# A change to a kernel

A Trainium2 kernel in raw Bass. Each change is traced through the code before it is run; then its result is given, and at the end why.

## The inputs

From the reference program:

~~~python
D_MODEL = 1024
BATCH = 1
SEQ = 512
DEPTH = 1
DEC_BATCH = 8
DEC_SEQ = 1
PAST_LEN = 2048
PAGE_SIZE = 128
D_MIX = 2 * D_MODEL
D_ATTN = D_MIX // 2
D_SSM = D_MIX - D_ATTN
MLA_HEADS = 8
QK_NOPE = 128
QK_ROPE = 64
V_HEAD = D_ATTN // MLA_HEADS
Q_RANK = 384
KV_RANK = 256
ROPE_THETA = 10000.0
SOFTMAX_SCALE = (QK_NOPE + QK_ROPE) ** -0.5
SSD_HEADDIM = 64
SSD_HEADS = D_SSM // SSD_HEADDIM
SSD_GROUPS = 2
HEADS_PER_GROUP = SSD_HEADS // SSD_GROUPS
D_STATE = 128
CONV_W = 4
CONV_DIM = D_SSM + 2 * SSD_GROUPS * D_STATE
CHUNK = 128
Q_BLOCK = 128
EPS = 1e-6
NEG_BIG = -1e30
SPLIT_POINTS = (Q_RANK,
                Q_RANK + KV_RANK,
                Q_RANK + KV_RANK + QK_ROPE,
                Q_RANK + KV_RANK + QK_ROPE + D_ATTN,
                Q_RANK + KV_RANK + QK_ROPE + D_ATTN + D_SSM,
                Q_RANK + KV_RANK + QK_ROPE + D_ATTN + D_SSM + CONV_DIM)
D_IN_PROJ = SPLIT_POINTS[-1] + SSD_HEADS
kernel_name = 'hymba_mla_ssd_decode_step'
~~~

The reference program's inputs, by name, type and shape:

~~~text
x_prompt: float32 [1, 512, 1024]
x_sample: float32 [8, 1, 1024]
cache_ckv: float32 [1, 160, 128, 256]
cache_krope: float32 [1, 160, 128, 64]
state_conv: float32 [1, 8, 3, 1536]
state_ssm: float32 [1, 8, 16, 64, 128]
page_table: int32 [8, 16]
norm_pre: float32 [1, 1024]
w_in: float32 [1, 1024, 4304]
q_a_norm: float32 [1, 384]
w_q_b: float32 [1, 384, 1536]
kv_a_norm: float32 [1, 256]
w_uk: float32 [1, 256, 8, 128]
w_uv: float32 [1, 256, 8, 128]
conv_w: float32 [1, 4, 1536]
conv_b: float32 [1, 1536]
dt_bias: float32 [1, 16]
a_log: float32 [1, 16]
d_skip: float32 [1, 16]
ssm_norm: float32 [1, 1024]
w_out: float32 [1, 2048, 1024]
norm_post: float32 [1, 1024]
~~~

## The kernel

This version passes the check below. Parts that the changes do not touch are left out, as marked.

~~~python
import concourse.bass as bass
from concourse import mybir
from contextlib import ExitStack
F = mybir.dt.float32
R = mybir.dt.float32r
I32 = mybir.dt.int32
ALU = mybir.AluOpType
ACT = mybir.ActivationFunctionType
AX = mybir.AxisListType
P = 128
D = 1024
NT, NB = 512, 8
# ... lines 13 to 17 left out
SH, HD, GR, NS = 16, 64, 2, 128
CH, NCH = 128, 4
XT = 12
# ... lines 21 to 26 left out
TILES = ([("qa", k) for k in range(3)] + [("c", k) for k in range(2)] + [("kd", 0)]
         + [("z", k) for k in range(4)] + [("x", k) for k in range(XT)] + [("z", k) for k in range(4, 16)])
# ... lines 29 to 32 left out
for _it in ITEMS:
    UNIT0.append(_u)
    _u += {"in": 2, "qb": 4, "out": _it[3] if _it[0] == "out" else 0}[_it[0]]
UNIT0.append(_u)
NIN_UNITS = UNIT0[NIN]
NSTEP = 2 * NPAGE
SLOT = [divmod(16 * 19 + 3 + 32 * n // 3, 16) for n in range(NSTEP)]
VSLOT = [divmod(min(16 * 19 + 32 * (n + 1) // 3 + 10, 16 * NIN - 1), 16) for n in range(NSTEP - 1)]
C_PRE, C_QA, C_KV, C_CW, C_CB, C_D, C_SN, C_PN = 0, 8, 11, 13, 61, 73, 81, 89
NCOL = 97
M_ID, M_ONE, M_TRI, M_MQ, M_ML = range(5)
T_E0, T_E1, T_RQ, T_RK = range(4)
NORM_TILES = [8, 3, 2, 4, 4, 16]
NORM_WIDTH = [D, QR, KVR, 512, 512, D]
SQ0 = [sum(NORM_TILES[:i]) for i in range(7)]
SUMS = [3, 2, 1, 0, 0, 12]
SUM0 = [sum(SUMS[:i]) for i in range(7)]
INV0 = [0, 2, 4, 6, 7, 8]
SHARE = 5
LAST = ((0, 4), (4, 7), (7, 8))
NOUT = 16
TOT0 = [0, 2, 4, 6, 6, 7]
RING = [("k", 0), ("k", 1)]
for _h in range(H):
    RING += [("t", _h, 0), ("t", _h, 1)] + ([("k", _h + 2)] if _h + 2 < H else []) + [("t", _h, 2), ("t", _h, 3)]
    RING += [("sum", _h // 2 - 1)] if _h in (3, 5) else []
RING_AT = {use: n for n, use in enumerate(RING)}
SLOT_QUADS = {1: {3: 0}, 2: {3: 1}, 3: {3: 2}, 4: {3: 3}, 5: {1: 4, 3: 5}, 6: {1: 6, 3: 7}, 7: {1: 8, 3: 9}}
ITEM_QUADS = {NIN + 2 * n: 10 + n for n in range(6)}
FIRST_NEEDS = {(NIN, 0): 13, (NIN, 6): 14, (NIN, 7): 15, (NIN + 1, 7): 16}
GROUP_SCALE = {4: (0, 1), 5: (2, 3), 6: (4, 5), 7: (6, 7)}
SSM_HIGH = {5: (0, 1), 6: (2, 3), 7: (4, 5, 6, 7)}
SSM_LOW = {5: (0, 1), 6: (2, 3), 7: (4, 5), 8: (6, 7)}
(X_KR, X_DT, X_AC, X_ACT, X_CK, X_RQ, X_QL, X_SELF) = (1, 2, 3, 4, 5, 6, 10, 11)
ZT = {}
XI = {}
for _i, _it in enumerate(ITEMS[:NIN]):
    if _it[0] == "in" and TILES[_it[1]][0] in "zx":
        (ZT if TILES[_it[1]][0] == "z" else XI)[TILES[_it[1]][1]] = _i
TB = TT * 4
A_, B_, C_, D_, K_ = 0, 16 * TB, 32 * TB, 44 * TB, 56 * TB
F_ = K_ + 4 * TB
G_ = F_ + 24576
H_ = G_ + 36864
def build(nc, a):
    ctx = ExitStack()
    BASE = (nc.sbuf_base + 63) // 64 * 64
    def at(name, shape, dt, off):
        return nc.alloc_sbuf_tensor_at(name, shape, dt, offset=BASE + off).ap()
    def sem(name):
        return ctx.enter_context(nc.semaphore(name))
    xw_hi = at("xw_hi", [P, KD, TT], R, A_)
    xw_lo = at("xw_lo", [P, KD, TT], R, A_ + 8 * TB)
    xdt = at("xdt", [P, NCH, D], F, A_)
    st = at("st", [P, NCH, D], F, A_ + 16384)
# ... lines 88 to 102 left out
    aexp = at("aexp", [P, SH], F, B_ + 11 * TB + 704)
    w_ukT = at("w_ukT", [P, H, KVR], F, B_ + 12 * TB)
    xbc = at("xbc", [P, XT, TT], F, C_)
# ... lines 106 to 113 left out
    q = at("q", [P, XT, TT], F, D_)
# ... lines 115 to 124 left out
    v = at("v", [P, NCH, H * VH], F, F_)
    pt = at("pt", [P, 1280], F, F_ + 16384)
    ea = at("ea", [P, 2, NT - CH], F, F_ + 21504)
    page = at("page", [P, 4, 4, 576], F, G_)
    dec = ([at(f"dec{k}", [P, NT], F, G_ + 24576 + 2048 * k) for k in range(4)]
           + [at("dec4", [P, NT], F, H_), at("dec5", [P, NT], F, H_ + 5 * TB)])
    cbt = at("cbt", [P, GR, NT], F, G_ + 16384)
    btok = at("btok", [P, NCH, GR, NS], F, G_ + 20480)
    stS = at("stS", [P, XT, 3, NB], F, H_ + TB)
    cvs = at("cvs", [P, 2, XT, NB], F, H_ + 5 * TB + 1024)
    kn = at("kn", [P, 2, NT], F, G_ + 10240)
    pr = at("pr", [P, 2, 1280], F, G_)
    w_uv = [at(f"w_uv{s}", [P, 2, 512], F, G_ + 4096 * s) for s in range(2)]
    w_uk = at("w_uk", [P, 2, 2, NOPE], F, G_ + 14336)
    xres_g = at("xres_g", [P, 7, TT], F, G_)
    r_pre = at("r_pre", [P, TT], F, H_)
    xres_u = at("xres_u", [P, TT], F, H_ + TB)
    u = [at("u0", [P, TT], F, H_ + TB), at("u1", [P, TT], F, H_ + 2 * TB)]
    sq = [at("sq0", [P, TT], F, H_ + 3 * TB), at("sq1", [P, TT], F, H_ + 4 * TB)]
    xdte = [at("xdte0", [P, 512], F, H_ + 3 * TB), at("xdte1", [P, 512], F, H_ + 4 * TB)]
    sqs = at("sqs", [P, TT], F, H_ + 5 * TB)
    psm = at("psm", [P, 2, P], F, H_ + 3 * TB)
    ptb = at("ptb", [P, 2, P], F, H_ + 4 * TB)
    o_lat = at("o_lat", [P, KVR], F, H_ + 5 * TB)
    o = H_ + 6 * TB
# ... lines 150 to 156 stand in the diff
        for s in shape[1:]:
            n *= s
        small[name] = at(name, shape, F, o)
        if name == "cm":
            CM_ = o
        if name == "qlp":
            dxs = at("dxs", [P, 2, 8, NB], F, o)
        if name == "ckbc":
            yt = at("yt", [P, NT], F, o)
            prod = at("prod", [P, 4, NS], F, o)
        if name == "olT":
            gacc = at("gacc", [P, NT], F, o)
        if name == "qru":
            ys = at("ys", [P, 8, NB], F, o)
            gs = at("gs", [P, 8, NB], F, o + 256)
            gq = at("gq", [P, 8, NB], F, o + 512)
            zs = at("zs", [P, 8, NB], F, o + 512)
            gsum = at("gsum", [P, GR, NB], F, o + 768)
        o += (n + 31) // 32 * 32
    ptab = at("ptab", [1, NB * NPAGE], I32, o)
# ... lines 177 to 183 stand in the diff
    def col(c):
        return cols[:, c:c + 1]
    pm = ctx.enter_context(nc.psum_tensor("pm", [P, 4, 512], F))
    px = ctx.enter_context(nc.psum_tensor("px", [P, 4, 512], F))
    ac_dram = nc.dram_tensor("ac_dram", [NCH, SH, CH], F, kind="Internal").ap()
    ds_dram = nc.dram_tensor("ds_dram", [2, SH, NB], F, kind="Internal").ap()
    bc_dram = nc.dram_tensor("bc_dram", [4 * NB, NS], F, kind="Internal").ap()
    s_const = sem("const_loaded")
    s_x = [sem(f"x_loaded{k}") for k in range(4)]
    s_wl = [sem(f"w_loaded{s}") for s in range(4)]
    s_uk = sem("w_ukT_loaded")
    s_pt = sem("page_table_loaded")
    s_pl = [sem(f"page_loaded{s}") for s in range(4)]
    s_out = sem("stored")
    s_acd, s_dsd, s_bcd = sem("acum_in_dram"), sem("dts_in_dram"), sem("bc_in_dram")
    s_dx, s_sts = sem("dx_loaded"), sem("conv_state_loaded")
    s_ea, s_bcs = [sem(f"ea_loaded{s}") for s in range(2)], [sem(f"bcs_loaded{s}") for s in range(2)]
# ... lines 201 to 209 stand in the diff
    a_qhi, a_dt, a_silu, a_tap = sem("qn_hi_done"), sem("dt_exp_done"), sem("silu_done"), sem("conv_tap_done")
    a_prob, a_ptb, a_zs = sem("sample_prob_done"), sem("ptb_copied"), sem("z_silu_done")
    a_cvs, a_bct, a_cp, a_dx = sem("conv_sample_silu"), sem("bc_t_copied"), sem("b_cb_copied"), sem("dx_exp_done")
    a_ea, a_dec, a_h, a_mhi = sem("ea_done"), sem("decay_done"), sem("state_decayed"), sem("mix_hi_done")
    a_v, a_p, a_ring = sem("v_copied"), sem("probs_done"), sem("ring_read")
    v_xlo, v_wlo, v_r, v_ev = sem("xw_lo_done"), sem("w_lo_done"), sem("norm_factor_done"), sem("projection_out")
    v_sqb, v_fs = sem("square_part_summed"), sem("qa_out_scaled")
    v_wpart = sem("first_w_lo_parts")
    v_order, v_aux, v_qa, v_qlo, v_ck = sem("vector_order"), sem("aux_read"), sem("qa_scaled"), sem("qn_lo_done"), sem("ckv_done")
    v_rq, v_dt, v_conv, v_smx, v_ol = (sem("q_rope_done"), sem("dt_steps"), sem("conv_done"), sem("sample_max_done"),
                                       sem("o_lat_read"))
    v_cs, v_xdt, v_st, v_dm, v_y = sem("conv_sample_done"), sem("xdt_done"), sem("states_done"), sem("decay_cb_done"), sem("y_done")
    v_dot = sem("sample_dots_done")
    a_shi, v_h, v_dx = sem("ssm_hi_done"), sem("sample_states_done"), sem("sample_dx_done")
    v_mlo, v_zs, a_zh = sem("mix_lo_done"), sem("sample_gated_copied"), sem("sample_gated_high")
    v_os, v_m, v_rs, v_mix, v_fin = sem("o_sample_gated"), sem("max_done"), sem("row_sum_done"), sem("attn_gated"), sem("y_out_done")
    g_init, g_sq, g_last = sem("pool_init"), sem("squares_used"), sem("xlast_saved")
    g_acm, g_n, g_gate, g_order = sem("acum_masked"), sem("probs_normed"), sem("ssm_gated"), sem("pool_order")
    p_acc, p_half, p_ss, p_aux = sem("acc_full"), sem("out_first_half_used"), sem("square_totals"), sem("aux_full")
    p_sc, p_tr, p_pv, p_pn = sem("page_scored"), sem("prob_transposed"), sem("o_lat_transposed"), sem("page_values_done")
    v_upd = sem("o_lat_updated")
    v_scaled, g_scaled, g_fin = sem("out_scaled"), sem("last_out_scaled"), sem("last_out_done")
    p_tot, g_xe, v_gs, v_sn = sem("group_total"), sem("x_to_end_done"), sem("sample_gated"), sem("sample_normed")
# ... lines 233 to 244 left out
    def quads(s, b):
        return [SLOT_QUADS[s][b]] if b in SLOT_QUADS.get(s, ()) else []
# ... lines 247 to 260 left out
    def _(sp):
# ... lines 262 to 297 left out
        for i in range(NIN):
# ... lines 299 to 302 left out
            if i == 15:
                sp.wait_ge(v_dt, 5)
# ... lines 305 to 307 left out
            if i == 31:
                sp.wait_ge(a_silu, XT)
# ... lines 310 to 317 left out
        def load_acb(h):
            if h >= 6:
                sp.wait_ge(p_y, (h - 6) // 2 + 1)
            sp.dma_start(dec[h % 6].rearrange("p (c l) -> p c l", c=NCH),
                         ac_dram[:, h, :].partition_broadcast(P)).then_inc(s_acb[h % 6], 16)
        def load_ea(t):
            if t >= 2:
                sp.wait_ge(v_y, t - 1)
            for hh in range(2):
                sp.dma_start(ea[64 * hh:64 * hh + 64, t % 2, :].rearrange("p (c l) -> p c l", c=NCH - 1),
                             ac_dram[1:NCH, 2 * t + hh, :].partition_broadcast(64)).then_inc(s_ea[t % 2], 16)
# ... lines 329 to 340 left out
        def store_state(b):
            sp.wait_ge(v_h, 8 * b + 8)
            sp.dma_start(a["o_ssms"][b], hring[b]).then_inc(s_hs0 if b < 2 else s_hst, 16)
# ... lines 344 to 367 left out
        sp.wait_ge(g_last, XT)
        sp.dma_start(a["o_xlast"], xlast).then_inc(s_out, 16)
# ... lines 370 to 372 left out
        sp.wait_ge(v_st, 2 * NCH)
        sp.dma_start(a["o_ssm"], st[:, NCH - 1, :]).then_inc(s_ssm, 16)
# ... lines 375 to 377 left out
        sp.wait_ge(p_st, 2 * NCH)
# ... lines 379 to 400 left out
        sp.wait_ge(s_hs0, 32)
# ... lines 402 to 439 left out
    def _(act):
# ... lines 441 to 454 left out
        def square(inst, j, src):
# ... lines 456 to 459 left out
            if inst in (3, 4):
                t = n - SQ0[3]
                act.wait_ge(p_st, 2 * NCH)
# ... lines 463 to 478 left out
        def out_root(h):
            act.wait_ge(p_ss, 7 + h)
            act.activation(r_pre[:, halves[h]], px[:, h, 0:HALF], ACT.Sqrt, bias=epsc, scale=1.0 / D).then_inc(a_rt, 1)
        def root(inst, dst):
            for h in range(2):
                act.wait_ge(p_ss, (2 * inst if inst < 5 else 6) + h + 1)
                act.activation(dst[:, halves[h]], px[:, h, 0:HALF], ACT.Sqrt, bias=epsc, scale=1.0 / NORM_WIDTH[inst])\
                   .then_inc(a_rt, 1)
        def group_root(g, dst):
            act.wait_ge(p_ring, RING_AT["sum", g] + 1)
            act.activation(dst[:, 0:NT], pm[:, bank(("sum", g)), :], ACT.Sqrt, bias=epsc, scale=1.0 / NORM_WIDTH[3 + g])\
               .then_inc(a_ring, 1)
        def tap(t):
# ... lines 492 to 494 left out
            act.activation(u[t % 2][:, 0:NT], xbc[:, t, 0:NT], ACT.Copy, scale=col(C_CW + 4 * t + 3)).then_inc(a_tap, 1)
        def silu_x(t):
            act.wait_ge(v_conv, t + 1)
            act.wait_ge(g_last, t + 1)
            act.activation(xbc[:, t, 0:NT], u[t % 2][:, 0:NT], ACT.Silu, bias=col(C_CB + t)).then_inc(a_silu, 1)
# ... lines 500 to 507 left out
        def sample_exp(n):
            g, p = n // NPAGE, n % NPAGE
            act.wait_ge(v_smx, n + 1)
            act.activation(alpha[:, n:n + 1], nmh[:, g, p:p + 1], ACT.Exp, bias=nmh[:, g, p + 1:p + 2], scale=-1.0)\
# ... lines 512 to 514 left out
            act.activation(psm[:, n % 2, :], px[:, n % 2, 0:P], ACT.Exp, bias=nmh[:, g, p + 1:p + 2],
# ... lines 516 to 519 left out
        def x_high(k):
            act.wait_ge(s_x[k // 2], 16)
            act.activation(xw_hi[:, k, :], xraw[:, k, :], ACT.Copy, scale=col(C_PRE + k)).then_inc(a_xhi, 1)
# ... lines 523 to 539 left out
        for i in range(NIN):
# ... lines 541 to 557 left out
            if i == 6:
                root(2, r_kv)
                for k in range(3):
                    act.wait_ge(v_qa, k + 1)
                    act.activation(qn_hi[:, k, :], first[:, k, :], ACT.Copy, scale=col(C_QA + k)).then_inc(a_qhi, 1)
            if i == 10:
                act.wait_ge(v_dt, 1)
                act.activation(dtw[:, 3, :], dtw[:, 2, :], ACT.Exp).then_inc(a_dt, 1)
                act.wait_ge(s_rows, 16)
                act.activation(aexp, rows[:, 1, :], ACT.Exp).then_inc(a_dt, 1)
            if i == 11:
                act.wait_ge(s_const, 16)
                act.activation(mask_r, cm[:, M_MQ, :], ACT.Copy).then_inc(a_mask, 1)
                act.wait_ge(a_mask, 1)
                act.activation(ident_r, cm[:, M_ID, :], ACT.Copy).then_inc(a_mask, 1)
            if i == 12:
                act.wait_ge(v_dt, 4)
                act.activation(dtw[:, 3, 0:64], dtw[:, 1, 0:64], ACT.Exp).then_inc(a_dt, 1)
                act.activation(ealast, dtw[:, 2, 0:64], ACT.Exp).then_inc(a_dt, 1)
            if i == 17:
                for t in range(4):
                    silu_z(t)
            for t in range(1, XT + 2, 2):
                if i == XI[1] + t:
                    for k in (t - 3, t - 2):
                        if k >= 0:
                            silu_x(k)
                if i == XI[1] + t + 1:
                    for k in (t - 1, t):
                        if k < XT:
                            tap(k)
            if i in (ZT[7] + 1, ZT[11] + 1):
                for t in range(4, 8) if i == ZT[7] + 1 else range(8, 12):
                    silu_z(t)
                if i == ZT[11] + 1:
                    act.wait_ge(v_cs, 1)
                    act.wait_ge(g_last, XT)
                    act.activation(xbc[:, 0:8, NT:TT], cvs[:, 0, 0:8], ACT.Silu).then_inc(a_cvs, 1)
# ... lines 596 to 603 stand in the diff
            for t in range(4 * (n % 2), 4 * (n % 2) + 4):
                act.activation(hring[b][:, t, :], hring[b][:, t, :], ACT.Copy, scale=dxs[:, 1, t, b:b + 1]).then_inc(a_h, 1)
        def gated_square(t):
            act.wait_ge(g_gate, t + 1)
            square(3 + t // 4, t % 4, xbc[:, t, 0:NT])
        def exp_ea(t):
            act.wait_ge(s_ea[t % 2], 32 * (t // 2 + 1))
            act.activation(ea[:, t % 2, :], ea[:, t % 2, :], ACT.Exp).then_inc(a_ea, 1)
        def copy_v(n):
            act.wait_ge(p_v, n + 1)
            act.activation(v[:, n % 4, 512 * (n // 4):512 * (n // 4) + 512], pm[:, 2 + n % 2, :], ACT.Copy).then_inc(a_v, 1)
        def copy_k(h):
            act.wait_ge(p_ring, RING_AT["k", h] + 1)
            if h >= 2:
                act.wait_ge(p_s, 4 * (h - 1))
            act.activation(kn[:, h % 2, :], pm[:, bank(("k", h)), :], ACT.Copy).then_inc(a_ring, 1)
        def exps(h, b):
            n_ = 4 * h + b
            act.wait_ge(v_m, n_ + 1)
            if h >= 2:
                act.wait_ge(p_ring, RING_AT["t", h - 2, 3] + 1)
            i0, n, k = poff(b), P * (b + 1), 4 * (h % 2) + b
            act.activation(pr[:, h % 2, i0:i0 + n], px[:, n_ % 3, 0:n], ACT.Exp, bias=nmx[:, k:k + 1], accum_out=rsum[:, k:k + 1])\
               .then_inc(a_p, 1)
# ... lines 628 to 636 left out
        def ssm_high(t):
            act.wait_ge(g_gm, t + 1)
            act.activation(mix_hi[:, 8 + t, 0:NT], xbc[:, t, 0:NT], ACT.Copy, scale=col(C_SN + t)).then_inc(a_shi, 1)
# ... lines 640 to 654 left out
        act.activation(dxs[:, 1], dxs[:, 1], ACT.Exp).then_inc(a_dx, 1)
        copy_k(0)
        copy_k(1)
        for s in range(-1, H):
            h = s + 1
            for b in range(4):
                if h < H:
                    exps(h, b)
                if s >= 0 and b >= 2:
                    copy_pt(s, b - 2)
                if b == 1 and 1 <= s <= 4:
                    gated_square(2 * s - 2)
            if s < 0:
                act.wait_ge(v_zs, 1)
                act.activation(mix_hi[:, 0:H, NT:TT], zs, ACT.Copy).then_inc(a_zh, 1)
                decays(5)
                continue
            if s:
                mix_high(s - 1)
            if 1 <= s <= 3:
                exp_ea(2 * s)
                decays(4 * s + 2)
            if s + 2 < H:
                copy_k(s + 2)
            if 1 <= s <= 3:
                decays(4 * s + 3)
            copy_pt(s, 2)
            copy_pt(s, 3)
            for b in range(4):
                for n in quads(s + 1, b):
                    state_decay(n)
            if 1 <= s <= 4:
                gated_square(2 * s - 1)
            if 1 <= s <= 3:
                exp_ea(2 * s + 1)
            if 1 <= s <= 2:
                decays(4 * s + 4)
                decays(4 * s + 5)
            for t in SSM_HIGH.get(s, ()):
                ssm_high(t)
            if s in (3, 5):
                group_root(s // 2 - 1, (r_pre, sqs)[s // 2 - 1])
            if s in (5, 6):
                hi(NIN + s - 5)
        mix_high(H - 1)
        hi(NIN + 2)
        for i in range(NIN, len(ITEMS)):
            if i + 3 < len(ITEMS):
                hi(i + 3)
            for n in item_quads(i):
                state_decay(n)
            if ITEMS[i][3] == 1:
                act.wait_ge(p_acc, UNIT0[i + 1])
                out_square((i - NIN) // 2)
            if i == NIN + NOUT - 1:
                act.wait_ge(p_tot, 1)
                act.activation(r_pre[:, 0:GR * NB], px[:, 0, 0:GR * NB], ACT.Sqrt, bias=epsc, scale=1.0 / 512).then_inc(a_rt, 1)
# ... lines 712 to 717 left out
    def _(dve):
# ... lines 719 to 758 left out
        def rope_k():
# ... lines 760 to 768 left out
            link(dve.tensor_tensor(krz[0][0:64, :], sq[0][0:64, :], sq[1][0:64, :], ALU.add))
            link(dve.tensor_tensor(krz[1][64:128, :], sq[0][64:128, :], sq[1][64:128, :], ALU.add))
        def rope_q(r):
# ... lines 772 to 779 left out
            dve.tensor_tensor(q[:, 8 + r, :], q[:, 8 + r, :], sq[0], ALU.add).then_inc(v_rq, 1)
            dve.wait_ge(v_rq, r + 1)
        def conv(t):
            dve.wait_ge(a_tap, t + 1)
            b = u[t % 2]
            for s in range(1, 4):
                last = dve.scalar_tensor_tensor(b[:, s:NT], xbc[:, t, 0:NT - s], col(C_CW + 4 * t + 3 - s), b[:, s:NT],
                                                ALU.mult, ALU.add)
# ... lines 788 to 797 left out
        def sample_sum(n):
# ... lines 799 to 803 left out
            link(dve.scalar_tensor_tensor(own, own, alpha[:, n:n + 1], rs[:, n:n + 1], ALU.mult, ALU.add))
            dve.wait_ge(p_pn, n + 1)
            dve.scalar_tensor_tensor(ckbc[:, g, :], ckbc[:, g, :], alpha[:, n:n + 1], px[:, 3, 0:KVR], ALU.mult, ALU.add)\
               .then_inc(v_upd, 1)
            if n % NPAGE == NPAGE - 1:
                link(dve.reciprocal(nmx[:, 3:4], own))
                dve.wait_ge(v_upd, n + 1)
                dve.tensor_scalar(o_lat, ckbc[:, g, :], nmx[:, 3:4], None, ALU.mult).then_inc(v_ol, 1)
        def sample_out_t(g):
            dve.wait_ge(p_pv, g + 1)
            dve.tensor_copy(olT[:, :, g, :], px[:, 2, KVR:2 * KVR].rearrange("p (r n) -> p r n", r=2)).then_inc(v_ol, 1)
        taps = cols[:, C_CW:C_CW + 4 * XT].rearrange("p (t k) -> p t k", k=4)
        new = [P, XT, NB]
        def sample_conv():
# ... lines 818 to 820 left out
            for k in range(3):
                link(dve.tensor_tensor(cvs[:, 1], stS[:, :, k, :], taps[:, :, k:k + 1].to_broadcast(new), ALU.mult))
                link(dve.tensor_tensor(cvs[:, 0], cvs[:, 0], cvs[:, 1], ALU.add))
            dve.tensor_tensor(cvs[:, 0], cvs[:, 0], cols[:, C_CB:C_CB + XT].unsqueeze(2).to_broadcast(new), ALU.add)\
# ... lines 825 to 846 left out
        for j in range(1, 4):
            dve.wait_ge(a_sq, 4 + j + 1)
            last = dve.tensor_tensor(sqb[:, 0, :], sqb[:, 0, :], sqb[:, j, :], ALU.add)
# ... lines 850 to 852 left out
        for i in range(NIN):
# ... lines 854 to 879 left out
            if i == 10:
                dve.wait_ge(p_aux, X_DT)
                dve.wait_ge(s_rows, 16)
                dve.wait_ge(g_init, 7)
                bias4 = rows[:, 0:1, :].to_broadcast([P, NCH, SH])
                link(dve.tensor_tensor(dtw[:, 0, 0:64].rearrange("p (c h) -> p c h", c=NCH),
                                       px[:, 0, 0:64].rearrange("p (c h) -> p c h", c=NCH), bias4, ALU.add))
                dve.tensor_tensor(dtw[0:NB, 0, 64:80], px[0:NB, 0, 64:80], rows[0:NB, 0, :], ALU.add).then_inc(v_aux, 1)
                dve.wait_ge(v_aux, X_DT)
                link(dve.tensor_scalar(dtw[:, 1, :], dtw[:, 0, :], 0.0, None, ALU.max))
                dve.scalar_tensor_tensor(dtw[:, 2, :], dtw[:, 0, :], -1.0, dtw[:, 0, :], ALU.mult, ALU.min).then_inc(v_dt, 1)
            if i == 11:
                e, w, s1, s2, m = dtw[:, 3, :], dtw[:, 4, :], dtw[:, 5, :], dtw[:, 0, :], dtw[:, 1, :]
                dve.wait_ge(a_dt, 2)
                link(dve.tensor_scalar(w, e, 2.0, None, ALU.add))
                link(dve.reciprocal(w, w))
                link(dve.tensor_tensor(s1, e, w, ALU.mult))
                link(dve.tensor_tensor(s2, s1, s1, ALU.mult))
                link(dve.tensor_scalar(w, s2, 1.0 / 17, None, ALU.mult))
                for c in (15, 13, 11, 9, 7, 5, 3):
                    link(dve.scalar_tensor_tensor(w, w, 1.0 / c, s2, ALU.add, ALU.mult))
                link(dve.scalar_tensor_tensor(w, w, 1.0, s1, ALU.add, ALU.mult))
                link(dve.scalar_tensor_tensor(dtt, w, 2.0, m, ALU.mult, ALU.add))
                da = dtw[:, 5, :].rearrange("p (c h) -> p c h", c=5)
                dve.scalar_tensor_tensor(da, dtt.rearrange("p (c h) -> p c h", c=5), -1.0,
                                         aexp.unsqueeze(1).to_broadcast([P, 5, SH]), ALU.mult, ALU.mult).then_inc(v_dt, 1)
                dve.wait_ge(v_dt, 2)
# ... lines 907 to 913 stand in the diff
                dve.wait_ge(v_aux, X_AC)
                dve.tensor_copy(dsample[:, SH:2 * SH], dtw[0:NB, 5, 64:80]).then_inc(v_dt, 1)
            if i == 13:
                dve.wait_ge(a_dt, 4)
                link(dve.tensor_copy(toend, dtw[:, 3, 0:64]))
                dve.wait_ge(p_aux, X_ACT)
                link(dve.tensor_copy(acT, px[0:64, 2, 0:P]))
                dve.tensor_copy(dsT, px[0:32, 2, P:P + NB]).then_inc(v_dt, 1)
                dve.tensor_copy(cktok, px[0:NB, 3, 0:KVR]).then_inc(v_aux, 1)
            if i == 14:
                dve.wait_ge(p_aux, X_CK)
                dve.tensor_copy(ckbc, px[:, 1, :].rearrange("p (g n) -> p g n", g=2)).then_inc(v_aux, 1)
            if i in (15, 16):
                rope_q(2 * (i - 15))
                rope_q(2 * (i - 15) + 1)
            if i == 17:
                dve.wait_ge(p_aux, X_QL)
                dve.wait_ge(g_init, 7)
                for r in range(2):
                    link(dve.tensor_copy(qlp[:, r, :, 0:H].rearrange("p b h -> p h b"),
                                         px[:, 0, 64 * r:64 * r + 64].rearrange("p (h b) -> p h b", h=H)))
                dup = px[:, 1, 0:64].rearrange("p (h b) -> p h b", h=H)
                link(dve.tensor_copy(qrl[0:64, :, 0:H].rearrange("p b h -> p h b"), dup[0:64]))
# ... lines 937 to 941 left out
            for t in range(XT):
                if i == XI[t | 1] + 2:
                    conv(t)
            if i == ZT[11] - 1:
                sample_conv()
        sample_sum(NSTEP - 1)
        sample_out_t(1)
        def head_wide(x, c, g):
            return x[:, SH * c + 8 * g:SH * c + 8 * g + 8].unsqueeze(2).to_broadcast([P, 8, HD])
        def wide(x):
            return x.rearrange("p (h e) -> p h e", e=HD)
        def scaled_x(n):
            c, g = n // 2, n % 2
            dve.wait_ge(p_x, n + 1)
            dve.tensor_tensor(wide(xdt[:, c, 512 * g:512 * g + 512]), wide(pm[:, n % 2, :]), head_wide(dtt, c, g), ALU.mult)\
               .then_inc(v_xdt, 1)
        def state(n):
            c, g = n // 2, n % 2
            cs = slice(512 * g, 512 * g + 512)
            if c:
                link(dve.tensor_tensor(wide(u[0][:, 0:512]), wide(st[:, c - 1, cs]), head_wide(ealast, c, g), ALU.mult))
            dve.wait_ge(p_st, n + 1)
            if c:
                dve.tensor_tensor(st[:, c, cs], u[0][:, 0:512], px[:, n % 2, :], ALU.add).then_inc(v_st, 1)
            else:
                dve.tensor_copy(st[:, c, cs], px[:, n % 2, :]).then_inc(v_st, 1)
            dve.wait_ge(v_st, n + 1)
        def head(h):
            dve.wait_ge(a_dec, h + 1)
            dve.tensor_tensor(dec[h % 6], dec[h % 6], cbt[:, h // 8, :], ALU.mult).then_inc(v_dm, 1)
        def y_pair(t):
            dve.wait_ge(p_y, t + 1)
            dve.wait_ge(a_ea, t + 1)
            link(dve.scalar_tensor_tensor(xbc[:, t, 0:NT], xbc[:, t, 0:NT], col(C_D + t), px[:, 3, :], ALU.mult, ALU.add))
            link(dve.tensor_tensor(yt[:, CH:NT], pm[:, 0, CH:NT], ea[:, t % 2, :], ALU.mult))
            dve.tensor_tensor(xbc[:, t, CH:NT], xbc[:, t, CH:NT], yt[:, CH:NT], ALU.add).then_inc(v_y, 1)
        def state_update(n):
            b, g = n // 2, n % 2
            if n == 0:
                dve.wait_ge(v_dx, 1)
            dve.wait_ge(s_bcs[b % 2], 16 * (b // 2 + 1))
            dve.wait_ge(a_h, 4 * n + 4)
            for t in range(4 * g, 4 * g + 4):
                dve.scalar_tensor_tensor(hring[b][:, t, :], bcs[b % 2][:, g, :], dxs[:, 0, t, b:b + 1], hring[b][:, t, :], ALU.mult, ALU.add).then_inc(v_h, 1)
        def dots(n):
            b, g = n // 2, n % 2
            state_update(n)
            dve.wait_ge(v_h, 4 * n + 4)
            link(dve.tensor_tensor(prod, hring[b][:, 4 * g:4 * g + 4, :], bcs[b % 2][:, 2 + g:3 + g, :].to_broadcast([P, 4, NS]), ALU.mult))
            dve.tensor_reduce(ys[:, 4 * g:4 * g + 4, b:b + 1], prod, AX.X, ALU.add).then_inc(v_dot, 4)
        def sample_gate():
            dve.wait_ge(v_dot, 8 * NB)
            link(dve.tensor_tensor(gs, xbc[:, 0:8, NT:TT], cols[:, C_D:C_D + 8].unsqueeze(2).to_broadcast([P, 8, NB]), ALU.mult))
            link(dve.tensor_tensor(gs, gs, ys, ALU.add))
            link(dve.tensor_tensor(gs, gs, z[:, 8:16, NT:TT], ALU.mult))
            link(dve.tensor_tensor(gq, gs, gs, ALU.mult))
            dve.tensor_reduce(gsum, gq.rearrange("p (g t) b -> p g b t", g=GR), AX.X, ALU.add).then_inc(v_gs, 1)
# ... lines 999 to 1018 left out
        def gated(h):
            b = u[h % 2]
            if h == 1:
                dve.wait_ge(s_bcd, 16)
            dve.wait_ge(p_o, 4 * h + 4)
            dve.tensor_tensor(b[:, 0:NT], pm[:, 3, :], z[:, h, 0:NT], ALU.mult).then_inc(v_mix, 1)
# ... lines 1025 to 1031 left out
        def masked_cb(g):
            dve.wait_ge(p_cb, g + 1)
            dve.tensor_tensor(cbt[:, g, :].rearrange("p (c l) -> p c l", c=NCH),
                              px[:, 2 + g, :].rearrange("p (c l) -> p c l", c=NCH),
                              cm[:, M_TRI:M_TRI + 1, :].to_broadcast([P, NCH, CH]), ALU.mult).then_inc(v_cb, 1)
        masked_cb(0)
        masked_cb(1)
        dve.wait_ge(v_cb, 2)
        for n in range(2 * NCH):
# ... lines 1041 to 1045 left out
        state(2 * NCH - 1)
# ... lines 1047 to 1057 left out
        for s in range(-1, H):
            h = s + 1
            for b in range(4):
                if h < H:
                    mask_max(h, b)
                if b == 0 and 2 <= s <= 3:
                    head(4 * s)
                    head(4 * s + 1)
                if b == 1 and 1 <= s <= 4:
                    y_pair(2 * s - 1)
                for n in quads(s, b):
                    dots(n)
                if h < H and b:
                    inverse_sum(h, b - 1)
            if h < H:
                inverse_sum(h, 3)
            if s < 0:
                continue
            if s in (4, 6):
                inverse(s // 2 + 1, (r_pre, sqs)[s // 2 - 2])
            if s:
                mix_low(s - 1)
            else:
                dve.wait_ge(a_zh, 1)
                dve.tensor_tensor(mixlo_a[:, 0:H, NT:TT], zs, mix_hi[:, 0:H, NT:TT].bitcast(F), ALU.subtract)
                head(5)
            if 1 <= s <= 3:
                head(4 * s + 2)
                head(4 * s + 3)
            if s <= 3:
                y_pair(2 * s)
            for t in SSM_LOW.get(s, ()):
                ssm_low(t)
            gated(s)
            if s in (5, 6):
                lo(NIN + s - 5)
        for t in SSM_LOW[8]:
            ssm_low(t)
        mix_low(H - 1)
        def finish_last(n):
            m0, m1 = LAST[n]
            x = outp[:, m0:m1, halves[1]]
            dve.wait_ge(v_ev, NIN_UNITS + 8 + m1)
            dve.tensor_tensor(x, x, r_pre[:, halves[1]].unsqueeze(1).to_broadcast([P, m1 - m0, HALF]), ALU.mult).then_inc(v_scaled, 1)
            dve.wait_ge(v_scaled, SHARE + n + 1)
            dve.tensor_tensor(x, x, xres_g[:, m0:m1, halves[1]] if m1 < 8 else xres_u[:, halves[1]].unsqueeze(1), ALU.add)\
               .then_inc(v_fin, 1)
        def finish(h, m):
            x = outp[:, m, halves[h]]
            dve.wait_ge(v_ev, NIN_UNITS + 8 * h + m + 1)
            dve.tensor_tensor(x, x, r_pre[:, halves[h]], ALU.mult).then_inc(v_scaled, 1)
        def residual(h, m):
            x = outp[:, m, halves[h]]
            dve.wait_ge(v_scaled, SHARE * h + m + 1)
            dve.tensor_tensor(x, x, (xres_g[:, m] if m < 7 else xres_u)[:, halves[h]], ALU.add).then_inc(v_fin, 1)
        lo(NIN + 2)
        for i in range(NIN, len(ITEMS)):
            if i + 3 < len(ITEMS):
                lo(i + 3)
            _, h, m, kk, _ = ITEMS[i]
            for n in item_quads(i - 1):
                dots(n)
# ... lines 1120 to 1138 left out
    def _(pool):
# ... lines 1140 to 1142 left out
        pool.memset(qrl, 0.0).then_inc(g_init, 1)
        pool.memset(qru, 0.0).then_inc(g_init, 1)
        pool.memset(dtw[:, 0, :], 0.0).then_inc(g_init, 1)
        for i in range(2):
            last = pool.memset(krz[i], 0.0)
            if i == 0:
                last.then_inc(g_order, 1)
        last.then_inc(g_init, 1)
        def total(inst):
            for j in range(SUMS[inst]):
                pool.wait_ge(a_sq, SQ0[inst] + j + 2)
                if j == 0 and inst:
                    pool.wait_ge(p_ss, 2 * inst if inst < 5 else 6)
                if SUM0[inst] + j:
                    pool.wait_ge(g_sq, SUM0[inst] + j)
                first_in = sq[SQ0[inst] % 2] if j == 0 else sqs
                pool.tensor_tensor(sqs, first_in, sq[(SQ0[inst] + j + 1) % 2], ALU.add).then_inc(g_sq, 1)
        for j in range(3):
            pool.wait_ge(a_sq, j + 2)
            if j:
                pool.wait_ge(g_sq, j)
            pool.tensor_tensor(sqs, sqa[:, 0, :] if j == 0 else sqs, sqa[:, j + 1, :], ALU.add).then_inc(g_sq, 1)
        for inst in range(1, 3):
            total(inst)
# ... lines 1167 to 1178 stand in the diff
            if n >= 2:
                pool.wait_ge(p_st, n - 1)
            pool.tensor_tensor(xdte[n % 2].rearrange("p (h e) -> p h e", e=HD),
# ... lines 1182 to 1190 stand in the diff
            k = 4 * (h % 2) + b
            pool.tensor_scalar(x, x, rsum[:, k:k + 1], 0.0, ALU.mult, ALU.add).then_inc(g_n, 1)
        def gate(t):
            pool.wait_ge(v_y, t + 1)
            pool.wait_ge(a_zs, 16)
            pool.tensor_tensor(xbc[:, t, 0:NT], xbc[:, t, 0:NT], z[:, 8 + t, 0:NT], ALU.mult).then_inc(g_gate, 1)
        def add_square(t):
            if t % 4 == 0:
                return
            pool.wait_ge(a_sq, SQ0[3] + t + 1)
            n = 3 * (t // 4) + t % 4 - 1
            if n == 3:
                pool.wait_ge(p_ring, RING_AT["sum", 0] + 1)
            if n:
                pool.wait_ge(g_sqg, n)
            pool.tensor_tensor(gacc, sq[SQ0[3] % 2][:, 0:NT] if t % 4 == 1 else gacc, sq[(SQ0[3] + t) % 2][:, 0:NT], ALU.add)\
                .then_inc(g_sqg, 1)
        def group_scale(t):
            pool.wait_ge(v_r, INV0[3 + t // 4] + 1)
# ... lines 1210 to 1218 stand in the diff
            for b in range(4):
                if h < H:
                    norm(h, b)
                if b == 1 and 1 <= s <= 4:
                    gate(2 * s - 1)
            if 1 <= s <= 4:
# ... lines 1225 to 1233 stand in the diff
                for t in GROUP_SCALE[s]:
                    group_scale(t)
        def out_add(h, j):
            hs = halves[h]
            pool.wait_ge(a_sq, SQ0[5] + 8 * h + j + 2)
            if j == 0:
                pool.wait_ge(p_ss, 6)
            pool.wait_ge(g_sq, SUM0[5] + 6 * h + j)
            pool.tensor_tensor(sqs[:, hs], sq[SQ0[5] % 2][:, hs] if j == 0 else sqs[:, hs],
                               sq[(SQ0[5] + j + 1) % 2][:, hs], ALU.add).then_inc(g_sq, 1)
        def out_finish(h, m):
            x, n = outp[:, m, halves[h]], (8 - SHARE) * h + m - SHARE
            if m == SHARE:
                pool.wait_ge(s_xr, 32)
                pool.wait_ge(v_r, INV0[5] + h + 1)
                pool.wait_ge(v_ev, NIN_UNITS + 8 * h + 8)
            pool.tensor_tensor(x, x, r_pre[:, halves[h]], ALU.mult).then_inc(g_scaled, 1)
            pool.wait_ge(g_scaled, n + 1)
            pool.tensor_tensor(x, x, (xres_g[:, m] if m < 7 else xres_u)[:, halves[h]], ALU.add).then_inc(g_fin, 1)
        for i in range(NIN, NIN + NOUT):
            m = (i - NIN) // 2
            if i % 2 and 1 <= m <= 6:
                out_add(0, m - 1)
# ... lines 1257 to 1261 left out
    def _(pe):
# ... lines 1263 to 1359 left out
        def extras(i):
# ... lines 1361 to 1371 left out
            if i == 10:
                pe.wait_ge(v_aux, X_KR)
                for c in range(NCH):
                    pe.transpose(px[:, 0, SH * c:SH * c + SH], first[0:SH, 5, CH * c:CH * c + CH], cm[0:SH, M_ID, 0:SH])
                pe.transpose(px[0:NB, 0, 64:80], first[0:SH, 5, NT:TT], cm[0:SH, M_ID, 0:SH]).then_inc(p_aux, 1)
            if i == 12:
                pe.wait_ge(v_dt, 2)
                pe.matmul(px[:, 1, 0:64], cm[:, M_TRI, :], dtw[:, 5, 0:64], start=True, stop=True)
                pe.matmul(px[:, 1, 64:128], cm[:, M_ONE, :], dtw[:, 5, 0:64], start=True, stop=True).then_inc(p_aux, 1)
            if i == 13:
                pe.wait_ge(v_dt, 4)
# ... lines 1383 to 1428 left out
        pe.wait_ge(a_silu, XT)
        for k in range(2):
            for c in range(2 * k, 2 * k + 2):
                for g in range(2):
                    last = pe.transpose(px[:, k, 256 * (c % 2) + P * g:256 * (c % 2) + P * g + P],
                                        xbc[:, 8 + g, CH * c:CH * c + CH], cm[:, M_ID, :])
            last.then_inc(p_b, 1)
        pe.wait_ge(v_ol, 4)
        for g in range(2):
            for c in range(NCH):
                cs = slice(CH * c, CH * c + CH)
                last = pe.matmul(px[:, 2 + g, cs], xbc[:, 8 + g, cs], xbc[:, 10 + g, cs], start=True, stop=True)
            last.then_inc(p_cb, 1)
        def xs_t(n):
# ... lines 1443 to 1446 left out
            for k in range(4):
                last = pe.transpose(pm[:, n % 2, P * k:P * k + P], xbc[:, 4 * g + k, CH * c:CH * c + CH], cm[:, M_ID, :])
# ... lines 1449 to 1464 left out
        def y_pair(t):
            g = t // 4
            pe.wait_ge(v_dm, 2 * t + 2)
            pe.wait_ge(v_st, 2 * NCH)
            pe.wait_ge(v_xdt, 2 * NCH)
            if t:
                pe.wait_ge(v_y, t)
            for c in range(NCH):
                for hh in range(2):
                    h = 2 * t + hh
                    pe.matmul(px[64 * hh:64 * hh + 64, 3, CH * c:CH * c + CH], xdt[:, c, HD * h:HD * h + HD],
                              dec[h % 6][:, CH * c:CH * c + CH], start=True, stop=True)
            for c in range(1, NCH):
                last = pe.matmul(pm[:, 0, CH * c:CH * c + CH], st[:, c - 1, P * t:P * t + P],
                                 xbc[:, 10 + g, CH * c:CH * c + CH], start=True, stop=True)
# ... lines 1480 to 1495 left out
        def scores(h):
            pe.wait_ge(a_ring, RING_AT["k", h] + 1)
            if h == 0:
                pe.wait_ge(a_mask, 2)
# ... lines 1500 to 1523 left out
        for n in range(2 * NCH):
            values_up(n)
            state(n)
            if n + 2 < 2 * NCH:
                xs_t(n + 2)
        pe.wait_ge(a_cvs, 2)
        pe.wait_ge(v_cb, 2)
        pe.transpose(px[0:32, 3, 0:P], cvs[:, 1, 8:12, :], cm[:, M_ID, :]).then_inc(p_bct, 1)
        pe.wait_ge(v_xdt, 2 * NCH)
# ... lines 1533 to 1536 left out
        for h in range(H):
            for r in range(2):
                last = pe.matmul(px[:, 3, 128 + NB * h:128 + NB * h + NB], w_uv[h // 4][:, r, VH * (h % 4):VH * (h % 4) + VH],
                                 olT[:, r, :, :].rearrange("p g (j k) -> p (g j) k", j=4)[:, :, h],
                                 start=r == 0, stop=r == 1)
        last.then_inc(p_os, 1)
        pe.wait_ge(v_st, 2 * NCH)
# ... lines 1544 to 1589 left out
def laid_out(x_prompt, x_sample, cache_ckv, cache_krope, state_conv, state_ssm, page_table, norm_pre, w_in,
# ... lines 1591 to 1599 left out
    o = np.cumsum([0, QR, KVR, ROPE, 1024, 1024, 1536, SH])
# ... lines 1601 to 1613 left out
    out["cols"] = np.concatenate(
        [columns(norm_pre[0]), columns(q_a_norm[0]), columns(kv_a_norm[0]),
         conv_w[0].reshape(4, XT, P).transpose(2, 1, 0).reshape(P, -1), columns(conv_b[0]),
         columns(np.repeat(d_skip[0], HD)), columns(ssm_norm[0]), columns(norm_post[0])], 1)
    out["rows"] = np.broadcast_to(np.stack([dt_bias[0], a_log[0]])[None], (P, 2, SH))
# ... lines 1619 to 1623 left out
    out["conv_state"] = state_conv[0].transpose(2, 1, 0).reshape(XT, P, 3, NB).transpose(1, 0, 2, 3)
# ... lines 1625 to 1651 left out
OUTS = {"o_y": (P, 8, TT), "o_ckv": (P, 2, TT), "o_kr": (ROPE, TT), "o_xlast": (P, XT, 11), "o_tail": (NB, 2, 1536),
        "o_ssm": (NS, D), "o_ssms": (NB, P, 8, NS)}
def kernel(**inputs):
# ... lines 1655 to 1670 left out
    ssm = got["o_ssm"].reshape(NS, SH, HD).transpose(1, 2, 0)
    ssms = got["o_ssms"].transpose(0, 2, 1, 3).reshape(NB, SH, HD, NS)
# ... lines 1673 to 1675 left out
~~~

## The check

Each version is built for the chip and then run in the instruction-level simulator with its race detector on. The run must end, and the outputs must be finite and agree with the reference within bounds. A version can fail by a data race, a semaphore race, a deadlock, NaN or inf, wrong values, a read of memory that it has not written, or a refusal by the build. The simulator fills memory that was never written with NaN and refuses most reads of bytes that still belong to an earlier tile.

## Change 1, to the kernel above

~~~diff
--- before.py
+++ after.py
@@ -150,7 +150,7 @@
     small = {}
     for name, shape in (("cm", [P, 5, P]), ("cols", [P, NCOL]), ("rows", [P, 2, SH]), ("qlp", [P, 2, NB, 32]),
                         ("qrl", [P, NB, 32]), ("qru", [P, NB, 32]), ("ckbc", [P, 2, KVR]), ("olT", [P, 2, 2, P]),
-                        ("xlast", [P, XT, 11]), ("dtt", [P, 80]), ("nacum", [P, 64]), ("toend", [P, 64]),
+                        ("xlast", [P, XT, 11]), ("dtt", [P, 80]), ("acum", [P, 64]), ("toend", [P, 64]),
                         ("ealast", [P, 64]), ("nmh", [P, 2, NPAGE + 1]), ("alpha", [P, NSTEP]), ("rs", [P, NSTEP]), ("lsum", [P, 2]), ("epsc", [P, 1]), ("nmx", [P, 8]),
                         ("rsum", [P, 8])):
         n = 4
@@ -177,7 +177,7 @@
     o += 512
     assert BASE + o <= nc.sbuf_usable_end, (BASE + o, nc.sbuf_usable_end)
     cm, cols, rows, qlp, qrl, qru = (small[k] for k in ("cm", "cols", "rows", "qlp", "qrl", "qru"))
-    ckbc, olT, xlast, dtt, nacum, toend, ealast = (small[k] for k in ("ckbc", "olT", "xlast", "dtt", "nacum", "toend", "ealast"))
+    ckbc, olT, xlast, dtt, acum, toend, ealast = (small[k] for k in ("ckbc", "olT", "xlast", "dtt", "acum", "toend", "ealast"))
     nmh, alpha, rs, lsum, epsc, nmx, rsum = (small[k] for k in ("nmh", "alpha", "rs", "lsum", "epsc", "nmx", "rsum"))
     ident_r = at("ident_r", [P, P], R, CM_ + 4 * P * M_MQ)
     mask_r = at("mask_r", [P, P], R, CM_ + 4 * P * M_ML)
@@ -201,9 +201,9 @@
     s_ssm, s_xr, s_cv = sem("final_state_stored"), sem("x_reloaded"), sem("conv_tail_stored")
     s_acb = [sem(f"acb_loaded{s}") for s in range(6)]
     s_hl, s_hst = [sem(f"state_loaded{s}") for s in range(NB)], sem("state_stored")
-    v_cb = sem("cb_masked")
+    s_hs0 = sem("early_states_stored")
     a_mask = sem("mask_rounded")
-    s_hs0 = sem("early_states_stored")
+    v_cb, a_fall = sem("cb_masked"), sem("decay_exponents_done")
     s_ukl = [sem(f"w_uk_loaded{s}") for s in range(2)]
     s_kv = [sem(f"w_uv_loaded{s}") for s in range(2)]
     a_xhi, a_whi, a_sq, a_rt = sem("xw_hi_done"), sem("w_hi_done"), sem("squares_done"), sem("roots_done")
@@ -596,8 +596,13 @@
                     act.activation(cvs[:, 1], cvs[:, 0], ACT.Silu).then_inc(a_cvs, 1)
         copy_ptb(NSTEP - 1)
         def decays(h):
-            act.wait_ge(g_acm, h + 1)
-            act.activation(dec[h % 6], dec[h % 6], ACT.Exp).then_inc(a_dec, 1)
+            act.wait_ge(s_acb[h % 6], 16 * (h // 6 + 1))
+            for c in range(NCH):
+                x = dec[h % 6][:, CH * c:CH * c + CH]
+                last = act.activation(x, x, ACT.Relu, bias=acum[:, SH * c + h:SH * c + h + 1], scale=-1.0)
+            last.then_inc(a_fall, 1)
+            act.wait_ge(a_fall, h + 1)
+            act.activation(dec[h % 6], dec[h % 6], ACT.Exp, scale=-1.0).then_inc(a_dec, 1)
         def state_decay(n):
             b = n // 2
             act.wait_ge(s_hl[b], 16)
@@ -907,7 +912,7 @@
             if i == 12:
                 dve.wait_ge(p_aux, X_AC)
                 link(dve.tensor_copy(dtw[:, 0, 0:64], px[:, 1, 0:64]))
-                dve.tensor_scalar(nacum, px[:, 1, 0:64], -1.0, None, ALU.mult).then_inc(v_dt, 1)
+                dve.tensor_copy(acum, px[:, 1, 0:64]).then_inc(v_dt, 1)
                 link(dve.tensor_tensor(dtw[:, 1, 0:64], px[:, 1, 64:128], dtw[:, 0, 0:64], ALU.subtract))
                 dve.tensor_copy(dtw[:, 2, 0:64], px[:, 1, 64:128]).then_inc(v_aux, 1)
                 link(dve.tensor_copy(dsample[:, 0:SH], dtt[0:NB, 64:80]))
@@ -1167,12 +1172,6 @@
         for t in range(XT):
             pool.wait_ge(v_ev, UNIT0[XI[t]] + 2)
             pool.tensor_copy(xlast[:, t, :], xbc[:, t, NT - 3:TT]).then_inc(g_last, 1)
-        def masked(h):
-            pool.wait_ge(s_acb[h % 6], 16 * (h // 6 + 1))
-            for c in range(NCH):
-                x = dec[h % 6][:, CH * c:CH * c + CH]
-                last = pool.tensor_scalar(x, x, nacum[:, SH * c + h:SH * c + h + 1], 0.0, ALU.add, ALU.min)
-            last.then_inc(g_acm, 1)
         for n in range(2 * NCH):
             c, g = n // 2, n % 2
             pool.wait_ge(v_xdt, n + 1)
@@ -1182,9 +1181,6 @@
                                xdt[:, c, 512 * g:512 * g + 512].rearrange("p (h e) -> p h e", e=HD),
                                toend[:, SH * c + 8 * g:SH * c + 8 * g + 8].unsqueeze(2).to_broadcast([P, 8, HD]),
                                ALU.mult).then_inc(g_xe, 1)
-            if 1 <= n <= 5:
-                masked(n - 1)
-        masked(5)
         def norm(h, b):
             pool.wait_ge(v_rs, 4 * h + b + 1)
             x = pr[:, h % 2, poff(b):poff(b) + P * (b + 1)]
@@ -1210,9 +1206,6 @@
             pool.tensor_tensor(xbc[:, t, 0:NT], xbc[:, t, 0:NT], (r_pre, sqs)[t // 4][:, 0:NT], ALU.mult).then_inc(g_gm, 1)
         for s in range(-1, H):
             h = s + 1
-            if 1 <= s <= 3:
-                masked(4 * s + 2)
-                masked(4 * s + 3)
             if s == 7:
                 for t in GROUP_SCALE[s]:
                     group_scale(t)
@@ -1225,9 +1218,6 @@
                 add_square(2 * s - 2)
             if 0 <= s <= 3:
                 gate(2 * s)
-            if 1 <= s <= 2:
-                masked(4 * s + 4)
-                masked(4 * s + 5)
             if 1 <= s <= 4:
                 add_square(2 * s - 1)
             if 4 <= s <= 6:
~~~

### Trace

1. The diff, hunk by hunk.
   - H1, H2: the small tile `nacum` [P, 64] becomes `acum`, with the same size and place in the list.
   - H3: `s_hs0` is created earlier, and `a_fall` is a new semaphore beside `v_cb`.
   - H4: `decays(h)` on ScalarE now waits on `s_acb[h % 6]`. It runs four Relu activations on `dec[h % 6]`, waits on `a_fall`, then runs Exp with scale -1.
   - H5: VectorE copies `px[:, 1, 0:64]` into `acum` instead of negating it.
   - H6 to H9: Pool loses `masked` and all its calls, and with them every increment of `g_acm`.

2. Arithmetic. Old: `x + nacum` then min with 0, so `dec = min(ac[l] - ac[p], 0)`, then Exp. New: an activation is func(scale * in + bias), so Relu(-ac[l] + ac[p]) = max(ac[p] - ac[l], 0), the exact negative of the old value. Exp with scale -1.0 gives the same argument. Does the affine lose bits? The Trainium skill (ScalarE: Activation LUTs) says the affine is one fused multiply-add with a single rounding, so scale -1 gives the same rounding as the subtraction. The clamp still precedes Exp, so entries below the diagonal give exp(0) = 1 and no inf. `masked_cb` has already multiplied `cbt` by `M_TRI`. The values agree.

3. Indices. For h=0 the bias columns `SH * c + h` are 0, 16, 32, 48. For h=7 they are 7, 23, 39, 55, and for h=15 they are 15, 31, 47, 63. All lie below 64, and the slices are [P, 1]. `x` covers columns 0:128 up to 384:512 of a [P, 512] tile. Source column c*16+h is chunk c, head h, which matches `dtw[:, 5, 0:64]` summed by the `M_TRI` matmul. The old Pool code used the same column.

4. Operand rules. ScalarE reads and writes fp32 SBUF, takes a [P, 1] pointer bias and an immediate scale. The copy in H5 reads fp32 PSUM into SBUF on VectorE with one PSUM input. Relu sits in every table set by the same page, so no missing table entry threatens the Exp beside it.

5. Who writes `acum` before its first read? VectorE at i == 12: `dve.tensor_copy(acum, px[:, 1, 0:64]).then_inc(v_dt, 1)`. The `v_dt` increments run: 1 at i == 10, 2 at i == 11, 3 for `acum`, 4 for `dsample`, 5 for `dsT`. ScalarE at its own i == 12 does `act.wait_ge(v_dt, 4)`, which needs increment 3. `decays` runs only after the NIN loop and `copy_ptb(NSTEP - 1)`. So the read on the new engine is ordered by that wait. The count is not altered, so `sp.wait_ge(v_dt, 5)` still holds. `acum` is named once in the list, and no printed overlay starts at its offset.

6. The PSUM bank in H5: the old instruction read the same 64 columns at the same point, after `p_aux, X_AC`. `v_aux` still follows from a later VectorE instruction, so the bank's release is unchanged.

7. Same-engine hazard inside `decays`. The four Relus write disjoint quarters and only the last increments `a_fall`. The Exp reads all 512 columns. Does one increment cover four writes? ScalarE's queue is strict FIFO, and the wait is on a completion-attached increment of the last one, so the first three have finished too. `act.wait_ge(a_fall, h + 1)` needs the calls in order 0, 1, 2, and so on. Printed: `decays(5)` at s = -1. s=1 gives 6, 7, 8, 9; s=2 gives 10, 11, 12, 13; s=3 gives 14, 15. Calls 0 to 4 are in left-out lines. The old form waited `g_acm, h + 1`, and `a_dec` is read by VectorE as h + 1, so the same order is assumed there. Could a later head satisfy an earlier wait? ScalarE is the only incrementer and blocks at each wait, so no.

8. `s_acb` waits. h=0 waits 16 on slot 0, h=6 waits 32, h=12 waits 48. Load 6 needs `p_y` >= 1, which needs `v_dm` 2, then `a_dec` 2, so `decays(0)` and `decays(1)` have passed. Load 12 needs `p_y` 4, hence `v_dm` 8 and heads 6 and 7 done. Load 11 needs `p_y` 3, and pair 2 reads slots 4 and 5. At most one DMA is thus in flight per semaphore, and 16k means full landing.

9. Overwrite of a `dec` slot: the DMA's `p_y` wait covers PE's reads. ScalarE's Relu and Exp precede them through `a_dec` and `v_dm`. VectorE's multiply waits `a_dec, h + 1`, incremented only by the Exp. No access is left between the DMA and the Exp by another engine.

10. Deadlock. Formerly ScalarE waited on Pool, which waited on the same `s_acb` value plus `v_xdt`, `p_st`, and earlier norms and gates. The new wait is a subset of that chain, and Pool has fewer waits, so no cycle can appear. Does anybody still wait on `g_acm`? No printed line does; the left-out lines cannot be checked.

11. Ordering lost with `g_acm`. ScalarE used to learn of Pool's progress there.
   - `sq` overlays `xdte`: `square` for inst 3 and 4 waits `p_st, 2 * NCH`, which needs Pool's xdte writes and PE's reads.
   - `pr` reuse: `exps(h)` for h >= 2 waits `p_ring` for ("t", h-2, 3), which needs Pool's norm of head h-2. The same wait covers `rsum` columns.
   - First `pr` write over `w_uv`: it waits `v_m`, which follows PE's scores; their place against the `olT` matmuls is left out, but Pool's mask never stood for those PE reads.
   - `xbc` squares wait `g_gate`, and `ssm_high` waits `g_gm`.
   - `r_pre` over `dec4`: `group_root(0)` waits `p_ring` for the sum, whose Pool squares run through t = 3. Head 10's use by PE's pair 5 was never ordered by `g_acm`, since masking precedes that read.

12. Ordering lost on Pool. Between xdte writes, `v_xdt` and `p_st, n - 1` remain; n=0 ran before any mask, and `toend` precedes `v_xdt` on VectorE. `norm` waits `v_rs`, `gate` waits `v_y` and `a_zs`. `gacc` overlays `olT`: `add_square(1)` waits `a_sq`, which needs `g_gate`, `v_y` and then `p_y`. PE's printed `olT` matmuls come ahead of its `v_st` wait for the later phase. That closes it.

13. `dec4` and `dec5` overlays (`r_pre`, `sqs`, `o_lat`, `cvs`). Could ScalarE now touch them too early? It writes only after `s_acb`, that is after the DMA itself overwrote the same 2048 bytes, and so inherits every wait of that DMA. The SP waits are left out but untouched.

14. Build. One added semaphore leaves the printed declarations under the 256 on the core, of which some are reserved. SBUF growth is zero. All printed uses of `nacum` are renamed.

15. Weighing. The algebra is exact, waits only shrink, and every new read has a writer ordered before it. The riskiest new access is ScalarE reading `acum`, closed by `act.wait_ge(v_dt, 4)`; next is the in-place Exp, closed by `a_fall`. The remaining risk is ordering that left-out lines drew from `g_acm`. The forecast is a pass.

Verdict before the run: it passes the check (chance of passing: 89 in 100).

### Result

The version passed the check. It also gave the right result on a Trainium2 chip.

## Why change 1 passed

A near version produced NaN or inf:

~~~text
NonfiniteError: dt.float32@dec5_113_set:[[512, 128], [1, 128]]_acted has 867 nonfinite elements, 5.291748046875%
~~~

From that version to this one (the hunks that bear on the fault; 7 others are left out):

~~~diff
--- before.py
+++ after.py
@@ -599,7 +599,9 @@
             act.wait_ge(s_acb[h % 6], 16 * (h // 6 + 1))
             for c in range(NCH):
-                last = act.activation(dec[h % 6][:, CH * c:CH * c + CH], dec[h % 6][:, CH * c:CH * c + CH], ACT.Exp,
-                                      bias=nacum[:, SH * c + h:SH * c + h + 1])
-            last.then_inc(a_dec, 1)
+                x = dec[h % 6][:, CH * c:CH * c + CH]
+                last = act.activation(x, x, ACT.Relu, bias=acum[:, SH * c + h:SH * c + h + 1], scale=-1.0)
+            last.then_inc(a_fall, 1)
+            act.wait_ge(a_fall, h + 1)
+            act.activation(dec[h % 6], dec[h % 6], ACT.Exp, scale=-1.0).then_inc(a_dec, 1)
         def state_decay(n):
             b = n // 2
@@ -972,5 +974,5 @@
         def head(h):
             dve.wait_ge(a_dec, h + 1)
-            dve.scalar_tensor_tensor(dec[h % 6], dec[h % 6], 3e38, cbt[:, h // 8, :], ALU.min, ALU.mult).then_inc(v_dm, 1)
+            dve.tensor_tensor(dec[h % 6], dec[h % 6], cbt[:, h // 8, :], ALU.mult).then_inc(v_dm, 1)
         def y_pair(t):
             dve.wait_ge(p_y, t + 1)
~~~

The place most easily broken is the clamp. `dec` is loaded with ac[l] and `acum` holds ac[p]; their difference `ac[l] - ac[p]` is positive where l is below p, because `acum` sums negative steps. The code now forms `ACT.Relu` with `bias=acum[...]` and `scale=-1.0`, that is max(ac[p] - ac[l], 0), and then `ACT.Exp, scale=-1.0`. Every Exp argument is at most 0, so every result is at most 1. `masked_cb` has already put zeros, through `M_TRI`, where the clamp acted.

The near version took `ACT.Exp` with `bias=nacum[...]` directly and clamped afterwards in `head`, with `3e38` and `ALU.min`. Its message names an `_acted` value of `dec5` with 867 nonfinite elements, 5.29%. That is 867 of 16384 = 128 x 128, the size of one chunk's activation. The Exp overflowed before `head` could clamp it. The check stops at the ScalarE output, so the later minimum could not help. The rule comes from the message and the check. Whether that minimum would rescue the near version on a chip was not run.

The split adds an in-place dependency on ScalarE. `last.then_inc(a_fall, 1)` and `act.wait_ge(a_fall, h + 1)` order the Exp behind the four Relus. `act.wait_ge(v_dt, 4)` puts the writing of `acum` before all of them.

The trace in hindsight. The forecast was right, and for the right cause. Step 2 decided it: the clamp precedes Exp, so no entry becomes inf. The near run's message confirms that this is the fragile point. Steps 5 and 7 close the two new orderings, and steps 8, 9 and 11 cover the waits that went with `g_acm`.

Two small slips. Step 14 says "All printed uses of `nacum` are renamed"; the read in `masked` is deleted with that function, and the others are renamed. Step 15 says "waits only shrink", but `act.wait_ge(a_fall, h + 1)` is a new wait; it cannot deadlock, since ScalarE's own earlier Relu raises that semaphore.

Step 7 assumed the order of `decays` 0 to 4, which stand in left-out lines. Step 10 could not see whether a left-out line waits on `g_acm`. Step 11 left the place of PE's `olT` matmuls against the scores open, and step 13 left the SP waits. The pass and the correct chip result speak against a fault in any of them, without displaying those lines.

To carry over. When an exponential over a full square moves or its clamp is rewritten, check that the clamp still bounds the argument before the Exp, since a minimum afterwards or a zero mask comes too late for a check on the Exp's own output. When that clamp becomes a separate in-place instruction, check the wait between it and the Exp.
